# A change to a kernel

A Trainium2 kernel in Tile for eight cores. Each change is traced through the code before it is run; then its result is given, and at the end why.

## The inputs

From the reference program:

~~~python
D_MODEL = 2048
BATCH = 1
SEQ = 256
DEPTH = 1
HEAD_DIM = 128
ATTN_WIDTH = D_MODEL // 2
N_ATTN_HEADS = ATTN_WIDTH // HEAD_DIM
CONV_WIDTH = D_MODEL - ATTN_WIDTH
CONV_K = 3
IN_WIDTH = 3 * ATTN_WIDTH + 3 * CONV_WIDTH
D_FF = ((8 * D_MODEL // 3 + 255) // 256) * 256
N_MOD = 9
Q_BLOCK = 128
FFN_RES = 0.5
EPS = 1e-6
kernel_name = "hymba_stickbreak_shortconv_macaron_adaln"
_drawn_inputs = setup_float32
def setup_float32(seed: int = 0) -> dict:
    key = jax.random.key(0)
    ks = jax.random.split(key, 13)
    f32 = jnp.float32
    def nrm(k, shape, scale):
        return jax.random.normal(k, shape, f32) * scale
    return {
        "x": nrm(ks[0], (BATCH, SEQ, D_MODEL), 1.0),
        "c": nrm(ks[1], (BATCH, D_MODEL), 1.0),
        "w_ada": nrm(ks[2], (DEPTH, D_MODEL, N_MOD * D_MODEL), 0.5 * D_MODEL ** -0.5),
        "b_ada": nrm(ks[3], (DEPTH, N_MOD * D_MODEL), 0.02),
        "w1_gu": nrm(ks[4], (DEPTH, D_MODEL, 2 * D_FF), D_MODEL ** -0.5),
        "w1_down": nrm(ks[5], (DEPTH, D_FF, D_MODEL), D_FF ** -0.5),
        "w_in": nrm(ks[6], (DEPTH, D_MODEL, IN_WIDTH), D_MODEL ** -0.5),
        "q_norm_w": 1.0 + nrm(ks[7], (DEPTH, HEAD_DIM), 0.02),
        "k_norm_w": 1.0 + nrm(ks[8], (DEPTH, HEAD_DIM), 0.02),
        "conv_w": nrm(ks[9], (DEPTH, CONV_K, CONV_WIDTH), CONV_K ** -0.5),
        "w_out": nrm(ks[10], (DEPTH, D_MODEL, D_MODEL), D_MODEL ** -0.5),
        "w2_gu": nrm(ks[11], (DEPTH, D_MODEL, 2 * D_FF), D_MODEL ** -0.5),
        "w2_down": nrm(ks[12], (DEPTH, D_FF, D_MODEL), D_FF ** -0.5),
    }
def setup_float32(seed=0):
    import zlib
    import numpy as np
    out = dict(_drawn_inputs(seed))
    spreads = {}
    factors = {'q_norm_w': 28.813, 'k_norm_w': 25.244}
    for name, (base, spread) in spreads.items():
        noise = np.random.default_rng([zlib.crc32(name.encode()), seed]).standard_normal(out[name].shape)
        drawn = base * np.exp(spread * noise) if base else spread * noise
        out[name] = __import__('jax').numpy.asarray(drawn.astype(out[name].dtype))
    for name, factor in factors.items():
        out[name] = (out[name] * factor).astype(out[name].dtype)
    return out
def setup_inputs():
    return {k: jnp.asarray(v).astype(jnp.bfloat16) for k, v in setup_float32(0).items()}
~~~

## The kernel

This version passes the check below.

~~~python
from concourse import mybir, bass
from concourse.libnrt import PhysicalAddress, get_dma_mask_from_physical, logical_to_physical_core_id
from concourse.kernels.custom_comms.operand import DstId, remote_transfer
BF = mybir.dt.bfloat16
F32 = mybir.dt.float32
ACT = mybir.ActivationFunctionType
ALU = mybir.AluOpType
ET = mybir.EngineType
EPS = 1e-6
D = 2048
FF = 704
QUEUE = 800000
def input_shard_spec():
    ax = ("core_a", "core_b", "hbm")
    return {"w1_down": (None, ax, None), "w2_down": (None, ax, None), "w_in": (None, None, "core_a")}
def kernel(tc, ins, outs):
    nc = tc.nc
    out = outs[0]
    pid = None
    issued = []
    def sync(a, b):
        tc.add_manual_dep(a.ins, b.ins.name, mybir.DependencyInfo(mybir.DependencyClass.Sync, mybir.DependencyReason.DATA), reason="order")
    def dma(out, in_, after=None):
        i = nc.sync.dma_start(out=out, in_=in_)
        if after is not None:
            sync(i, after)
        size = max(out.nbytes(), 1 << 15)
        ahead = 0
        for j, n in reversed(issued):
            ahead += n
            if ahead > QUEUE:
                sync(i, j)
                break
        issued.append((i, size))
        return i
    v, s, g, pe = nc.vector, nc.scalar, nc.gpsimd, nc.tensor
    with tc.sbuf_pool(name="sb", bufs=1) as sb, tc.psum_pool(name="pp", bufs=8) as pp:
        def ps(cols=512, dt=F32):
            return pp.tile([128, cols], dt, name="ps", tag="ps")
        def T(shape, dt, name, **kw):
            return sb.tile(shape, dt, name=name, **kw)
        r_ss = [T([128, 8, 2], F32, "r_ss0")]
        r_md = T([128, 8, 4], F32, "r_md")
        bufU = [T([128, 2048], BF, f"bufU{h}") for h in range(2)]
        bufP = [T([128, 2048], BF, f"bufP{h}") for h in range(2)]
        bufH = [T([128, 2080], BF, f"bufH{h}") for h in range(2)]
        view = lambda b, f: b[:, 0:8 * f].rearrange("p (r f) -> p r f", r=8)
        r_fin = [view(bufU[i], 256) for i in range(2)]
        r_a1 = [view(bufP[h], 256) for h in range(2)]
        r_a2 = r_a1
        r_mx = r_a1
        r_h2 = [view(bufH[h], 260 - 2 * h) for h in range(2)]
        r_h3 = [view(bufH[h], 258 + 2 * h) for h in range(2)]
        r_ss = [r[:] for r in r_ss]
        recvs = r_ss + [r_md[:]] + [b[:] for b in bufU + bufP + bufH]
        w_gu = T([128, 16, 2, FF], BF, "w_gu")
        w_mx = T([128, 16, 128], BF, "w_mx")
        w_dn = T([128, 6, D], BF, "w_dn")
        xf = T([128, 16, 768], BF, "xf", tag="w_in")[:].rearrange("p a b -> p (a b)")[:, 0:2 * D].rearrange("p (h n) -> p h n", h=2)
        w_out = T([128, 16, 256], BF, "w_out")
        ada = {}
        ORDER = [1, 0, 2, 4, 3, 5, 7, 6, 8]
        brow = T([128, 256], BF, "brow")
        xin = T([128, 2, 256], BF, "xin")
        cin = T([128, 16], BF, "cin")
        cw = T([128, 2, 3], BF, "cw")
        sel = T([128, 8], F32, "sel")
        isat = T([128, 1], F32, "isat")
        qkw = T([128, 2], BF, "qkw")
        def load_ada(k):
            m = ORDER[k]
            ada[k] = T([128, 16, 256], BF, f"ada{k}", tag=f"ada{k % 3}")
            for a in range(4):
                dma(out=ada[k][:, 4 * a:4 * a + 4, :], in_=ins["w_ada"][0].rearrange("(p k) n -> p k n", k=16)[:, 4 * a:4 * a + 4, bass.ds(pid * 256 + D * m, 256)])
        def load_gu(w, pairs=range(8), after=None, small=()):
            gv = w.rearrange("(k p) n -> p k n", p=128)
            todo = list(small)
            for q in pairs:
                for hf in range(2):
                    dma(out=w_gu[:, 2 * q:2 * q + 2, hf, :], in_=gv[:, 2 * q:2 * q + 2, bass.ds(pid * FF + 5632 * hf, FF)], after=after if (q, hf) == (0, 1) else None)
                    if todo:
                        todo.pop(0)()
        def load_x(q):
            dma(out=xf[:, :, 512 * q:512 * q + 512], in_=ins["x"][0].rearrange("(h p) n -> p h n", p=128)[:, :, 512 * q:512 * q + 512])
        def mix_gu():
            for q in range(2):
                for hf in range(2):
                    v.tensor_copy(w_mx[:, 8 * q:8 * q + 8, 64 * hf:64 * hf + 64], w_gu[:, 8 * q:8 * q + 8, hf, 640:704])
        def load_dn(w, c0=0):
            for c in range(c0, 5):
                for e in range(2):
                    dma(out=w_dn[:, c, 1024 * e:1024 * e + 1024], in_=w[128 * c:128 * c + 128, 1024 * e:1024 * e + 1024])
            dma(out=w_dn[64:128, 5, :], in_=w[640:704, :])
        def load_cw(a):
            dma(out=cw[:, a, :], in_=ins["conv_w"][0].rearrange("k n -> n k")[bass.ds((pid & 3) * 256 + 128 * a, 128), :])
        small = [
            lambda: load_x(1),
            lambda: None,
            lambda: None,
            lambda: load_x(2),
            lambda: load_cw(0),
            lambda: load_x(3),
            lambda: load_cw(1),
            lambda: dma(out=qkw[:, 0:1], in_=ins["q_norm_w"].rearrange("o n -> n o")),
            lambda: dma(out=qkw[:, 1:2], in_=ins["k_norm_w"].rearrange("o n -> n o")),
            lambda: dma(out=isat[:], in_=sel[:, bass.ds(pid, 1)]),
        ]
        v.memset(brow[:], 0.0)
        v.memset(sel[:, 0:4], 1.0)
        v.memset(sel[:, 4:8], 0.0)
        v.memset(w_dn[0:64, 5, :], 0.0)
        s.dma_start(out=xf[:, :, 0:512], in_=ins["x"][0].rearrange("(h p) n -> p h n", p=128)[:, :, 0:512])
        s.dma_start(out=cin[:], in_=ins["c"][0].rearrange("(p k) -> p k", k=16))
        pid = nc.sync.partition_id()
        dma(out=xin[:], in_=ins["x"][0].rearrange("(h p) n -> p h n", p=128)[:, :, bass.ds(pid * 256, 256)])
        load_ada(0)
        dma(out=brow[0:9, :], in_=ins["b_ada"][0].rearrange("(m n) -> m n", m=9)[:, bass.ds(pid * 256, 256)])
        load_ada(1)
        def load_in(w_in):
            inv = ins["w_in"][0].rearrange("(k p) n -> p k n", p=128)
            for ty in range(3):
                for a in range(4):
                    dma(out=w_in[:, 4 * a:4 * a + 4, 256 * ty:256 * ty + 256], in_=inv[:, 4 * a:4 * a + 4, bass.ds((pid & 3) * 256 + 1024 * ty, 256)])
        def load_out():
            for a in range(4):
                dma(out=w_out[:, 4 * a:4 * a + 4, :], in_=ins["w_out"][0].rearrange("(k p) n -> p k n", p=128)[:, 4 * a:4 * a + 4, bass.ds(pid * 256, 256)])
        ident = T([128, 128], BF, "ident")
        identF = T([128, 128], F32, "identF")
        oneD = T([128, 128], BF, "oneD")
        onesF = T([128, 128], F32, "onesF")
        ones1 = T([128, 1], BF, "ones1")
        nhalf = T([128, 4], F32, "nhalf")
        maskM = T([128, 128], BF, "maskM")
        zer = T([128, 257], F32, "zer")
        s.preload_act_table(ACT.Silu)
        g.memset(identF[:], 0.0)
        g.affine_select(out=identF[:], in_=identF[:], compare_op=ALU.not_equal, fill=1.0, base=0, pattern=[[-1, 128]], channel_multiplier=1)
        g.memset(maskM[:], 0.0)
        g.affine_select(out=maskM[:], in_=maskM[:], compare_op=ALU.is_gt, fill=-1e30, base=0, pattern=[[-1, 128]], channel_multiplier=1)
        v.tensor_copy(ident[:], identF[:])
        v.memset(onesF[:], 1.0)
        v.memset(ones1[:], 1.0)
        v.memset(oneD[:], 1.0 / 128)
        v.memset(nhalf[:], -0.5)
        v.memset(zer[:], 0.0)
        v.memset(zer[:, 0:1], 1.0)
        with tc.collective(replica_groups=[list(range(8))], shared_outs=recvs, sems=24) as cc:
            semi = [0]
            def bcast(dst, src, a2a=False):
                sem = cc.sems[semi[0]]
                semi[0] += 1
                kw = dict(rearrange="R p S f -> S p R f") if a2a else dict(repeat="R p f -> S p R f")
                n = cc.remote_dma_broadcast_einops(dst, src[:], remote_sem=sem, **kw)
                return lambda: cc.wait_inc(sem, n, acquire=[dst])
            def to0(dsts, srcs):
                sems = cc.sems[semi[0]:semi[0] + len(srcs)]
                semi[0] += len(srcs)
                for arm in tc.SwitchCoreId([ET.Pool]):
                    rank = arm.logical % 8
                    p0 = logical_to_physical_core_id(arm.logical - rank, arm.node_id_4, trn_type="TRN2")
                    free = get_dma_mask_from_physical(int(arm) % 128, p0)
                    mask = sum(1 << e for e in [e for e in range(16) if free >> e & 1][:8])
                    pa = PhysicalAddress.from_phys(p0)
                    for dst, src, sem in zip(dsts, srcs, sems):
                        cc.remote_dma_fused([remote_transfer(dst_ids=[DstId(rid=pa.rid, pnc=pa.pnc)], dma_engine_mask=mask, remote_sem=sem.sem, src=src[:], dst=dst[:, rank, :])])
                    if rank == 0:
                        for dst, sem in zip(dsts, sems):
                            cc.wait_inc(sem, 64, acquire=[dst])
            with tc.manual_schedule(engines={ET.PE, ET.SP, ET.Activation, ET.DVE, ET.Pool}):
                body(nc, tc, ins, out, locals())
def body(nc, tc, ins, out, L):
    v, s, g, pe = nc.vector, nc.scalar, nc.gpsimd, nc.tensor
    T, ps, bcast, to0 = L["T"], L["ps"], L["bcast"], L["to0"]
    ident, identF, oneD, onesF, ones1, nhalf, maskM, zer = (L[k] for k in ("ident", "identF", "oneD", "onesF", "ones1", "nhalf", "maskM", "zer"))
    w_gu, w_mx, w_dn, xf, w_out, ada, ORDER, brow = (L[k] for k in ("w_gu", "w_mx", "w_dn", "xf", "w_out", "ada", "ORDER", "brow"))
    xin, cin, cw, qkw, isat = (L[k] for k in ("xin", "cin", "cw", "qkw", "isat"))
    r_ss, r_md, r_a1, r_h2, r_mx, r_h3, r_a2, r_fin = (L[k] for k in ("r_ss", "r_md", "r_a1", "r_h2", "r_mx", "r_h3", "r_a2", "r_fin"))
    mm = pe.matmul
    load_ada, load_in, load_out, load_gu, load_dn, small, bufU, sync = (L[k] for k in ("load_ada", "load_in", "load_out", "load_gu", "load_dn", "small", "bufU", "sync"))
    mix_gu = L["mix_gu"]
    cact = T([128, 16], BF, "cact")
    s.activation(cact[:], cin[:], ACT.Silu)
    def warm(n):
        p = ps()
        for _ in range(n):
            mm(p[:], lhsT=oneD[:], rhs=oneD[:].unsqueeze(1).to_broadcast([128, 4, 128]), start=True, stop=True)
    mod = {}
    def mods(k, t=None):
        m = ORDER[k]
        p = ps(2)
        for kk in range(16):
            for i in range(2):
                mm(p[:, i:i + 1], lhsT=ada[k][:, kk, 128 * i:128 * i + 128], rhs=cact[:, kk:kk + 1], start=(kk == 0 and i == 0), stop=False, skip_group_check=True)
        for i in range(2):
            last = mm(p[:, i:i + 1], lhsT=brow[:, 128 * i:128 * i + 128], rhs=ident[:, m:m + 1], start=False, stop=True, skip_group_check=True)
        if t is None:
            t = mod[m] = T([128, 2], F32, f"mod{m}")[:]
        if m in (1, 4, 7):
            v.tensor_scalar(t, p[:], 1.0, None, ALU.add)
        elif m in (2, 8):
            v.tensor_scalar(t, p[:], 0.5, None, ALU.mult)
        else:
            v.tensor_copy(t, p[:])
        return last
    X0 = T([128, 2, 256], F32, "X0", tag="Xa")
    X1 = T([128, 2, 256], F32, "X1")
    pt = ps(512, BF)
    for i in range(2):
        for h in range(2):
            pe.transpose(pt[:, 256 * i + 128 * h:256 * i + 128 * h + 128], xin[:, h, 128 * i:128 * i + 128], ident[:])
    v.tensor_copy(X0[:].rearrange("p i t -> p (i t)"), pt[:])
    def ssq_sq(k, X, halves):
        t0, t1 = 128 * halves[0], 128 * halves[-1] + 128
        sq = T([128, 2, t1 - t0], BF, f"sq{k}", tag="sq", bufs=1)
        s.activation(sq[:], X[:, :, t0:t1], ACT.Square, scale=D ** -0.5)
        return sq
    def ssq_mm(sq, dst, split=False):
        n = sq.shape[-1] // 128
        p = ps(2)
        for a in range(n):
            for i in range(2):
                mm(p[:, a:a + 1], lhsT=sq[:, i, 128 * a:128 * a + 128], rhs=ones1[:], start=(i == 0), stop=(i == 1))
        if split:
            v.tensor_scalar(dst[:, 0:1], p[:, 0:1], EPS / 8, None, ALU.add)
            v.scalar_tensor_tensor(dst[:, 1:2], p[:, 0:1], EPS / 8, dst[:, 0:1], ALU.add, ALU.subtract)
        else:
            v.tensor_scalar(dst, p[:, 0:n], EPS / 8, None, ALU.add)
    nr = {}
    def red(k, src, split=True):
        n = 1 if split else src.shape[-1]
        ms = T([128, n], F32, f"ms{k}")
        if split:
            v.tensor_reduce(ms[:], src, mybir.AxisListType.XY, ALU.add)
        else:
            v.tensor_reduce(ms[:], src.rearrange("p r n -> p n r"), mybir.AxisListType.X, ALU.add)
        r = T([128, n], F32, f"r{k}")
        g.tensor_tensor(r[:], ms[:], nhalf[:, 0:n], ALU.pow)
        nr[k] = r
    def rdg(k):
        r = nr[k]
        dg = [T([128, 128], F32, f"dg{k}_{a}", tag=f"dg{a}") for a in range(r.shape[-1])]
        for a, t in enumerate(dg):
            v.tensor_scalar(t[:], identF[:], r[:, a:a + 1], None, ALU.mult)
        nr[k] = dg
    def rmm(k, copy=True):
        p = ps(256)
        for a, t in enumerate(nr[k]):
            mm(p[:, 128 * a:128 * a + 128], lhsT=onesF[:], rhs=t[:], start=True, stop=True)
        if not copy:
            return p
        rs = T([128, 128], F32, f"rs{k}", tag=f"rs{(k - 1) % 2}")
        s.activation(rs[:], p[:, 0:128], ACT.Copy)
        return rs
    def hred(k, src):
        red(k, src[:, :, -2:])
    hs = {}
    def hs1(k, h, X, sc, n):
        hb = T([128, 2 * n + 2], BF, f"hb{k}", tag=f"hb{h}")
        hv = hb[:, 0:2 * n].rearrange("p (i t) -> p i t", i=2)
        x = X[:, :, 128 * h:128 * h + 128]
        sq = ssq_sq(k, X, [h])
        s.activation(hv[:, 0, 0:128], x[:, 0, :], ACT.Copy, scale=sc[:, 0:1])
        v.tensor_scalar(hv[:, 1, 0:128], x[:, 1, :], sc[:, 1:2], None, ALU.mult)
        hs[k] = hb, hv, sq, n
    def hs_sh(k, sh):
        v.tensor_copy(hs[k][1][:, :, 128:129], sh.rearrange("p (i o) -> p i o", o=1))
    def hs2(k, dst):
        hb, hv, sq, n = hs[k]
        ssq_mm(sq, hb[:, 2 * n:2 * n + 2], True)
    def hs3(k, dst):
        return bcast(dst, hs[k][0])
    def hk(buf, n, kc):
        return buf[:, kc // 2, n * (kc % 2):n * (kc % 2) + n]
    ss0 = T([128, 2], F32, "ss0")
    ssq_mm(ssq_sq(0, X0, [0, 1]), ss0[:])
    w = bcast(r_ss[0], ss0)
    md = T([128, 4], F32, "md")
    mods(0, md[:, 0:2])
    w()
    red(0, r_ss[0], False)
    R = nr[0]
    def xn(q):
        for h in range(2):
            a = xf[:, h, 512 * q:512 * q + 512]
            if q and h:
                s.activation(a, a, ACT.Copy, scale=R[:, h:h + 1])
            else:
                v.tensor_scalar(a, a, R[:, h:h + 1], None, ALU.mult)
    px = [None] * 4
    def xt(q):
        px[q] = [ps(512, BF) for _ in range(2)]
        for a in range(4):
            for h in range(2):
                o = 256 * (a // 2) + 128 * h
                pe.transpose(px[q][a % 2][:, o:o + 128], xf[:, h, 512 * q + 128 * a:512 * q + 128 * a + 128], ident[:])
    def h1(kc):
        return bufU[kc // 8][:, 256 * (kc % 8):256 * (kc % 8) + 256]
    def xh(q):
        for a in range(4):
            kc = 4 * q + a
            sc, sh = r_md[:, kc // 2, kc % 2:kc % 2 + 1], r_md[:, kc // 2, 2 + kc % 2:3 + kc % 2]
            p = px[q][a % 2][:, 256 * (a // 2):256 * (a // 2) + 256]
            if a % 2:
                s.activation(h1(kc), p, ACT.Identity, scale=sc, bias=sh)
            else:
                v.tensor_scalar(h1(kc), p, sc, sh, ALU.mult, ALU.add)
    xn(0)
    warm(4)
    xt(0)
    gate = mods(1, md[:, 2:4])
    w = bcast(r_md[:], md)
    load_gu(ins["w1_gu"][0], after=gate, small=small)
    load_dn(ins["w1_down"][0])
    load_ada(2)
    load_ada(3)
    load_ada(4)
    warm(2)
    w()
    pg = [ps() for _ in range(5)]
    xh(0)
    for q in range(8):
        if q in (1, 3, 5):
            xn((q + 1) // 2)
            xt((q + 1) // 2)
            xh((q + 1) // 2)
        for hf in range(2):
            for kc in (2 * q, 2 * q + 1):
                for c in range(5):
                    mm(pg[c][:, 256 * hf:256 * hf + 256], lhsT=w_gu[:, kc, hf, 128 * c:128 * c + 128], rhs=h1(kc),
                       start=(kc == 0 and hf == 0), stop=(kc == 15), skip_group_check=True)
    w_in = T([128, 16, 768], BF, "w_in", tag="w_in")
    load_in(w_in)
    pg.append(ps())
    mix_gu()
    for kc in range(16):
        mm(pg[5][:, 0:256], lhsT=w_mx[:, kc, :], rhs=h1(kc), start=(kc == 0), stop=(kc == 15))
    act = T([128, 6, 256], BF, "act")
    v.memset(act[0:64, 5, :], 0.0)
    def glu(gp, up, dst, lo=0, src_lo=None):
        n = dst.shape[-1]
        sg = T([128, 256], F32, "sg", tag="sg", bufs=2)
        s.activation(sg[lo:128, 0:n], gp, ACT.Silu)
        v.tensor_tensor(dst, sg[lo:128, 0:n], up, ALU.mult)
    for c in range(5):
        glu(pg[c][:, 0:256], pg[c][:, 256:512], act[:, c, :])
    glu(pg[5][0:64, 0:256], pg[5][64:128, 0:256], act[64:128, 5, :], lo=64)
    dsrc = [T([128, 8, 256], BF, f"dsrc{h}") for h in range(2)]
    pq = {}
    def down_q(h, q, blocks=(0, 1, 2, 3)):
        if 0 in blocks:
            pq[h, q] = ps()
        p = pq[h, q]
        for b in blocks:
            kc = 4 * q + b
            for c in range(6):
                mm(p[:, 128 * b:128 * b + 128], lhsT=w_dn[:, c, 128 * kc:128 * kc + 128], rhs=act[:, c, 128 * h:128 * h + 128], start=(c == 0), stop=(c == 5))
        if 3 not in blocks:
            return
        o = dsrc[h][:, 2 * q:2 * q + 2, :].rearrange("p s f -> p (s f)")
        if q % 2:
            s.activation(o, p[:], ACT.Copy)
        else:
            v.tensor_copy(o, p[:])
    def sum8(recv, wait):
        wait()
        p = ps(recv.shape[-1])
        for r in range(8):
            mm(p[:], lhsT=ident[:], rhs=recv[:, r, :], start=(r == 0), stop=(r == 7))
        return p
    def resid(X, p, gain, Xp, h):
        for i in range(2):
            v.scalar_tensor_tensor(X[:, i, 128 * h:128 * h + 128], p[:, 128 * i:128 * i + 128], gain[:, i:i + 1], Xp[:, i, 128 * h:128 * h + 128], ALU.mult, ALU.add)
    s.preload_act_table(ACT.Sigmoid)
    h2w, ssw = [None, None], [None, None]
    def mid(h, w):
        p = sum8(r_a1[h], w)
        resid(X1, p, mod[2], X0, h)
    def mid1(p, h, i):
        v.scalar_tensor_tensor(X1[:, i, 128 * h:128 * h + 128], p[:, 128 * i:128 * i + 128], mod[2][:, i:i + 1], X0[:, i, 128 * h:128 * h + 128], ALU.mult, ALU.add)
    cvg = T([128, 1], F32, "cvg")
    g.tensor_scalar(cvg[:], isat[:], -1.0, 1.0, ALU.mult, ALU.add)
    cwf = T([128, 2, 3], F32, "cwf")
    g.tensor_scalar(cwf[:], cw[:], cvg[:], None, ALU.mult)
    qkf = T([128, 1], F32, "qkf")
    g.tensor_tensor(qkf[:], qkw[:, 0:1], qkw[:, 1:2], ALU.mult)
    g.tensor_scalar(qkf[:], qkf[:], 128 ** -0.5, -1.0, ALU.mult, ALU.add)
    g.tensor_scalar(qkf[:], qkf[:], isat[:], 1.0, ALU.mult, ALU.add)
    cu = T([128, 2, 258], BF, "cu")
    g.memset(cu[:, :, 0:2], 0.0)
    cdiag = T([128, 3, 2, 128], BF, "cdiag")
    for k in range(3):
        for a in range(2):
            v.tensor_scalar(cdiag[:, k, a, :], ident[:], cwf[:, a, k:k + 1], None, ALU.mult)
    kT = T([128, 2, 256], BF, "kT")
    vS = T([128, 2, 256], BF, "vS")
    p_ = T([128, 2, 258], F32, "p_")
    P = T([128, 2, 258], F32, "P")
    shw = T([128, 3, 2], F32, "shw")
    shq = T([128, 2], F32, "shq")
    st = [dict(), dict()]
    def proj(h, slot, blocks=(0, 1)):
        if slot == 0 and 0 in blocks:
            h2w[h]()
        n = 129 - h
        if 0 in blocks:
            st[h][slot] = ps()
        p = st[h][slot]
        for kc in range(16):
            for a in blocks:
                mm(p[:, n * a:n * a + n], lhsT=w_in[:, kc, 256 * slot + 128 * a:256 * slot + 128 * a + 128], rhs=hk(r_h2[h], n, kc),
                   start=(kc == 0 and a == 0), stop=(kc == 15), skip_group_check=True)
    def ev(h, slot, split=False):
        d = st[h]
        n = 129 - h
        pv = d[slot][:, 0:2 * n].rearrange("p (a t) -> p a t", a=2)
        if h == 0:
            v.tensor_copy(shw[:, slot, :].rearrange("p (a o) -> p a o", o=1), pv[:, :, 128:129])
            if slot == 0:
                v.tensor_scalar(shq[:], shw[:, 0, :], qkf[:], None, ALU.mult)
        t = T([128, 2, 128], F32, f"t{h}{slot}", tag=f"t{slot}")
        d["t"] = t
        v.tensor_tensor(t[:], pv[:, :, 0:128], d["R"][:].unsqueeze(1).to_broadcast([128, 2, 128]), ALU.mult)
        if slot == 0:
            qT = T([128, 2, 128], BF, f"qT{h}")
            sq = T([128, 2, 128], BF, f"sqq{h}", tag="sqq")
            for a in range(2):
                s.activation(sq[:, a, :], t[:, a, :], ACT.Square, bias=shw[:, 0, a:a + 1])
            for a in range(2):
                s.activation(qT[:, a, :], t[:, a, :], ACT.Identity, scale=qkf[:], bias=shq[:, a:a + 1])
            d.update(qT=qT, sqq=sq)
        elif slot == 1:
            sq = T([128, 2, 128], BF, f"sqk{h}", tag="sqk")
            for a in range(2):
                s.activation(sq[:, a, :], t[:, a, :], ACT.Square, bias=shw[:, 1, a:a + 1])
            d.update(sqk=sq)
            if not split:
                ev1b(h)
    def ev1a(h):
        ev(h, 1, True)
    def ev1b(h):
        d = st[h]
        kk = T([128, 2, 128], F32, f"kk{h}", tag="kk")
        for a in range(2):
            v.tensor_scalar(kk[:, a, :], d["t"][:, a, :], shw[:, 1, a:a + 1], None, ALU.add)
        d.update(kk=kk)
    def ev2a(h):
        ev(h, 2)
    def ev2b(h):
        d = st[h]
        vT = T([128, 2, 128], BF, f"vT{h}")
        for a in range(2):
            s.activation(vT[:, a, :], d["t"][:, a, :], ACT.Identity, bias=shw[:, 2, a:a + 1])
        d.update(vT=vT)
    def ev2c(h):
        d = st[h]
        vT = d["vT"]
        v.tensor_tensor(cu[:, :, 2 + 128 * h:130 + 128 * h], d["kk"][:], vT[:], ALU.mult)
    def qn1(h):
        d = st[h]
        p = ps(4)
        for e, sq in enumerate((d["sqq"], d["sqk"])):
            for a in range(2):
                mm(p[:, 2 * e + a:2 * e + a + 1], lhsT=sq[:, a, :], rhs=oneD[:, 0:1], start=True, stop=True)
        d["np"] = p
    def qn1b(h):
        d = st[h]
        p = d["np"]
        ms = T([128, 4], F32, f"msk{h}")
        v.tensor_scalar(ms[:], p[:, 0:4], EPS, None, ALU.add)
        rq = T([128, 6], F32, f"rq{h}")
        g.tensor_tensor(rq[:, 0:4], ms[:], nhalf[:, 0:4], ALU.pow)
        g.tensor_scalar(rq[:, 4:6], rq[:, 0:2], -1.0, None, ALU.mult)
        d.update(rq=rq)
    def qdg(h):
        d = st[h]
        d["dg"] = [T([128, 128], F32, f"dgk{h}{a}", tag=f"dg{a}") for a in range(2)]
        for a in range(2):
            v.tensor_scalar(d["dg"][a][:], identF[:], d["rq"][:, 2 + a:3 + a], None, ALU.mult)
    def qmm(h):
        d = st[h]
        d["qp"] = p = ps(256)
        for a in range(2):
            mm(p[:, 128 * a:128 * a + 128], lhsT=onesF[:], rhs=d["dg"][a][:], start=True, stop=True)
    def kTm(h):
        d = st[h]
        v.tensor_tensor(kT[:, :, 128 * h:128 * h + 128], d["kk"][:], d["qp"][:].rearrange("p (a t) -> p a t", a=2), ALU.mult)
    def vtr(h):
        d = st[h]
        p = ps(256, BF)
        for a in range(2):
            pe.transpose(p[:, 128 * a:128 * a + 128], d["vT"][:, a, :], ident[:])
        d["vp"] = p
    def vtc(h):
        p = st[h]["vp"]
        s.activation(vS[:, :, 128 * h:128 * h + 128], p[:].rearrange("p (a t) -> p a t", a=2), ACT.Copy)
    def zz1(h):
        d = st[h]
        N = 128 * (h + 1)
        z = ps()
        d.update(z=z)
        d.update(sg=T([128, 2, 256], F32, f"sz{h}", tag="sz"), at=T([128, 2, 256], BF, f"at{h}", tag="at"))
        g.memset(p_[:, :, N:N + 1], 0.0)
        for a in range(2):
            mm(z[:, 256 * a + N - 128:256 * a + N], lhsT=ident[:], rhs=maskM[:], start=(a == 0), stop=False, skip_group_check=True)
            mm(z[:, 256 * a:256 * a + N], lhsT=d["qT"][:, a, :], rhs=kT[:, a, 0:N], start=False, stop=True, skip_group_check=True)
    def zz2(h, a):
        d = st[h]
        N = 128 * (h + 1)
        zv = d["z"][:, 256 * a:256 * a + N]
        s.activation(p_[:, a, 0:N], zv, ACT.Sigmoid, scale=d["rq"][:, 4 + a:5 + a])
        s.activation(d["sg"][:, a, 0:N], zv, ACT.Sigmoid, scale=d["rq"][:, a:a + 1])
    def zz3(h, a):
        N = 128 * (h + 1)
        v.tensor_tensor_scan(P[:, a, 1:N + 1][:, ::-1], p_[:, a, 1:N + 1][:, ::-1], zer[:, 0:N], 0.0, ALU.mult, ALU.add)
    def zz4(h, a):
        d = st[h]
        N = 128 * (h + 1)
        v.tensor_tensor(d["at"][:, a, 0:N], d["sg"][:, a, 0:N], P[:, a, 1:N + 1], ALU.mult)
    def zz(h):
        zz1(h)
        for a in range(2):
            zz2(h, a)
            zz3(h, a)
            zz4(h, a)
    def conv(h):
        d = st[h]
        p = ps(256)
        for a in range(2):
            for k in range(3):
                mm(p[:, 128 * a:128 * a + 128], lhsT=cdiag[:, k, a, :], rhs=cu[:, a, k + 128 * h:k + 128 + 128 * h], start=(k == 0), stop=(k == 2))
        d["cp"] = p
    def convy(h):
        d = st[h]
        y = T([128, 256], F32, f"y{h}", tag="y")
        v.tensor_tensor(y[:], d["cp"][:], d["qT"][:].rearrange("p a t -> p (a t)"), ALU.mult)
        d.update(y=y)
    def aT(h):
        d = st[h]
        pa = ps(512, BF)
        for a in range(2):
            for b in range(h + 1):
                pe.transpose(pa[:, 256 * a + 128 * b:256 * a + 128 * b + 128], d["at"][:, a, 128 * b:128 * b + 128], ident[:])
        d["pa"] = pa
    def aTc(h):
        d = st[h]
        pa = d["pa"]
        t_ = T([128, 2, 256], BF, f"aT{h}", tag="aT")
        N = 128 * (h + 1)
        v.tensor_copy(t_[:, :, 0:N], pa[:].rearrange("p (a s) -> p a s", a=2)[:, :, 0:N])
        d.update(aT=t_)
    def av(h):
        d = st[h]
        po = ps(256)
        for a in range(2):
            for b in range(h + 1):
                mm(po[:, 128 * a:128 * a + 128], lhsT=vS[:, a, 128 * b:128 * b + 128], rhs=d["aT"][:, a, 128 * b:128 * b + 128], start=(b == 0), stop=(b == h))
        ob = T([128, 256], BF, f"ob{h}")
        v.scalar_tensor_tensor(ob[:], po[:], isat[:], d["y"][:], ALU.mult, ALU.add)
        d["w"] = bcast(r_mx[h], ob)
    h3w, ss3 = [None, None], [None, None]
    X2 = T([128, 2, 256], F32, "X2", tag="Xa")
    po = {}
    def outp(h):
        st[h]["w"]()
        po[h] = ps(256)
        for kc in range(16):
            for i in range(2):
                mm(po[h][:, 128 * i:128 * i + 128], lhsT=w_out[:, kc, 128 * i:128 * i + 128], rhs=r_mx[h][:, kc // 2, 128 * (kc % 2):128 * (kc % 2) + 128],
                   start=(kc == 0 and i == 0), stop=(kc == 15), skip_group_check=True)
    def x2(h, i):
        v.scalar_tensor_tensor(X2[:, i, 128 * h:128 * h + 128], po[h][:, 128 * i:128 * i + 128], mod[5][:, i:i + 1], X1[:, i, 128 * h:128 * h + 128], ALU.mult, ALU.add)
    for q in range(4):
        pq[0, q] = ps()
    def dnA(c, kc):
        mm(pq[0, kc // 4][:, 128 * (kc % 4):128 * (kc % 4) + 128], lhsT=w_dn[:, c, 128 * kc:128 * kc + 128], rhs=act[:, c, 0:128],
           start=(c == 0 and kc % 4 == 0), stop=(c == 5), skip_group_check=True)
    for c in range(4):
        for kc in range(16):
            dnA(c, kc)
    for q in range(4):
        for c in (4, 5):
            for kc in range(4 * q, 4 * q + 4):
                dnA(c, kc)
        o = dsrc[0][:, 2 * q:2 * q + 2, :].rearrange("p s f -> p (s f)")
        if q % 2:
            s.activation(o, pq[0, q][:], ACT.Copy)
        else:
            v.tensor_copy(o, pq[0, q][:])
    wA = bcast(r_a1[0], dsrc[0], a2a=True)
    mods(2)
    load_ada(5)
    down_q(1, 0)
    down_q(1, 1)
    mods(3)
    load_ada(6)
    mid(0, wA)
    hs1(1, 0, X1, mod[4], 129)
    down_q(1, 2, (0, 1))
    mods(4)
    load_out()
    load_gu(ins["w2_gu"][0], range(2))
    load_ada(7)
    load_gu(ins["w2_gu"][0], range(2, 8))
    hs2(1, r_h2[0])
    hs_sh(1, mod[3])
    h2w[0] = hs3(1, r_h2[0])
    down_q(1, 2, (2, 3))
    down_q(1, 3)
    wB = bcast(r_a1[1], dsrc[1], a2a=True)
    warm(3)
    proj(0, 0, (0,))
    hred(1, r_h2[0])
    rdg(1)
    st[0]["R"] = rmm(1)
    proj(0, 0, (1,))
    ev(0, 0)
    pB = sum8(r_a1[1], wB)
    mid1(pB, 1, 0)
    mid1(pB, 1, 1)
    hs1(2, 1, X1, mod[4], 128)
    warm(2)
    proj(0, 1)
    ev1a(0)
    hs2(2, r_h2[1])
    h2w[1] = hs3(2, r_h2[1])
    ev1b(0)
    qn1(0)
    qn1b(0)
    proj(0, 2)
    qdg(0)
    qmm(0)
    kTm(0)
    ev2a(0)
    zz1(0)
    zz2(0, 0)
    zz2(0, 1)
    proj(1, 0)
    zz3(0, 0)
    zz4(0, 0)
    zz3(0, 1)
    zz4(0, 1)
    ev2b(0)
    hred(2, r_h2[1])
    aT(0)
    ev2c(0)
    vtr(0)
    aTc(0)
    vtc(0)
    rdg(2)
    conv(0)
    convy(0)
    st[1]["R"] = rmm(2)
    av(0)
    ev(1, 0)
    proj(1, 1)
    ev(1, 1)
    warm(2)
    mods(5)
    load_ada(8)
    load_dn(ins["w2_down"][0])
    qn1(1)
    qn1b(1)
    warm(1)
    mods(6)
    qdg(1)
    outp(0)
    qmm(1)
    x2(0, 0)
    x2(0, 1)
    hs1(3, 0, X2, mod[7], 128)
    kTm(1)
    proj(1, 2, (0,))
    hs2(3, r_h3[0])
    h3w[0] = hs3(3, r_h3[0])
    zz1(1)
    zz2(1, 0)
    zz2(1, 1)
    proj(1, 2, (1,))
    zz3(1, 0)
    zz4(1, 0)
    ev2a(1)
    ev2b(1)
    zz3(1, 1)
    zz4(1, 1)
    ev2c(1)
    warm(3)
    act2 = act
    shg = T([128, 11], F32, "shg")
    late = T([128, 6144], F32, "late", tag="w_in")
    bufP1 = L["bufP"][1]
    G3 = late[:, 3072:3328]
    gs = T([128, 2, 256], BF, "gs")
    ones = T([128, 128], BF, "ones")
    v.memset(ones[:], 1.0)
    cactF = T([128, 16], F32, "cactF")
    v.tensor_copy(cactF[:], cact[:])
    pgs = [None, None]
    rs3 = [None, None]
    def blk(h, j):
        n, per = 128 + h, 4 - h
        return pgs[h][j // per], n * (j % per)
    def up2(h, kc):
        n = 128 + h
        if kc == 0:
            h3w[h]()
            pgs[h] = [ps() for _ in range(3 + h)]
        for j in range(10):
            p, o = blk(h, j)
            mm(p[:, o:o + n], lhsT=w_gu[:, kc, j % 2, 128 * (j // 2):128 * (j // 2) + 128], rhs=hk(r_h3[h], n, kc),
               start=(kc == 0 and o == 0), stop=(kc == 15), skip_group_check=True)
    def up2_mix(h):
        n = 128 + h
        p, o = blk(h, 10)
        for kc in range(16):
            mm(p[:, o:o + n], lhsT=w_mx[:, kc, :], rhs=hk(r_h3[h], n, kc), start=(kc == 0 and o == 0), stop=(kc == 15), skip_group_check=True)
    def shift2(qs):
        for q in qs:
            m = min(3, 11 - 3 * q)
            pv = pgs[1][q][:, 0:129 * m].rearrange("p (j t) -> p j t", t=129)
            v.tensor_copy(shg[:, 3 * q:3 * q + m].rearrange("p (j o) -> p j o", o=1), pv[:, :, 128:129])
    def glu2a(h, q):
        n, per = 128 + h, 4 - h
        tt = late[:, 1536 * h:1536 * h + 1408].rearrange("p (j t) -> p j t", t=128)
        m = min(per, 11 - per * q)
        pv = pgs[h][q][:, 0:n * m].rearrange("p (j t) -> p j t", t=n)
        v.tensor_tensor(tt[:, per * q:per * q + m, :], pv[:, :, 0:128], rs3[h][:].unsqueeze(1).to_broadcast([128, m, 128]), ALU.mult)
    def glu2b(h, c):
        tt = late[:, 1536 * h:1536 * h + 1408].rearrange("p (j t) -> p j t", t=128)
        jg, ju = (2 * c, 2 * c + 1) if c < 5 else (10, 10)
        lo = 0 if c < 5 else 64
        hi = 128 if c < 5 else 64
        sg = T([128, 256], F32, "sg", tag="sg", bufs=2)
        s.activation(sg[lo:128, 0:128], tt[0:hi, jg, :], ACT.Silu, bias=shg[0:hi, jg:jg + 1])
        v.scalar_tensor_tensor(act2[lo:128, c, 128 * h:128 * h + 128], tt[lo:128, ju, :], shg[lo:128, ju:ju + 1], sg[lo:128, 0:128], ALU.add, ALU.mult)
    LAG = 10
    for k in range(16 + LAG):
        if k < 16:
            up2(0, k)
        if k == 0:
            vtr(1)
            vtc(1)
            aT(1)
            aTc(1)
            conv(1)
            convy(1)
        if k == 1:
            av(1)
            s.preload_act_table(ACT.Silu)
            hred(3, r_h3[0])
            rdg(3)
        if k == 3:
            rs3[0] = rmm(3)
        if k == 2:
            mods(7)
        if k == 4:
            outp(1)
            x2(1, 0)
            x2(1, 1)
            hs1(4, 1, X2, mod[7], 129)
            hs_sh(4, mod[6])
        if k == 6:
            hs2(4, r_h3[1])
            h3w[1] = hs3(4, r_h3[1])
        if k >= LAG:
            up2(1, k - LAG)
        if k == LAG:
            hred(4, r_h3[1])
            rdg(4)
        if k == LAG + 1:
            rs3[1] = rmm(4)
        if k == 9:
            X2t = late[:, 4096:4608].rearrange("p (h f) -> p h f", h=2)
            px = ps()
            for h in range(2):
                for i in range(2):
                    o = 256 * h + 128 * i
                    mm(px[:, o:o + 128], lhsT=X2[:, i, 128 * h:128 * h + 128], rhs=identF[:], start=True, stop=True)
            s.activation(X2t.rearrange("p h f -> p (h f)"), px[:], ACT.Copy)
        if k == 12:
            acc = late[:, 4608:4864]
            mix_gu()
            ac2 = late[:, 4864:5120]
            v.tensor_scalar(acc, brow[:], identF[:, 8:9], None, ALU.mult)
            v.tensor_scalar(ac2, ada[8][:, 0, :], cactF[:, 0:1], None, ALU.mult)
            for kk in range(1, 16):
                a = acc if kk % 2 else ac2
                v.scalar_tensor_tensor(a, ada[8][:, kk, :], cactF[:, kk:kk + 1], a, ALU.mult, ALU.add)
            v.tensor_tensor(acc, acc, ac2, ALU.add)
            v.tensor_copy(gs[:, 0, :], acc)
            v.tensor_tensor(gs[:, 1, :], acc, gs[:, 0, :], ALU.subtract)
        if k == 15:
            up2_mix(0)
            for q in range(3):
                glu2a(0, q)
    up2_mix(1)
    shift2(range(3))
    for c in range(4):
        glu2b(0, c)
    shift2([3])
    for c in range(4, 6):
        glu2b(0, c)
    for q in range(4):
        glu2a(1, q)
    for c in range(6):
        glu2b(1, c)
    dw = []
    pd = [ps() for _ in range(4)]
    for c in range(6):
        for n in range(4):
            mm(pd[n][:], lhsT=act2[:, c, 0:128], rhs=w_dn[:, c, 512 * n:512 * n + 512], start=(c == 0), stop=(c == 5))
    for n in range(4):
        o = dsrc[0][:, 2 * n:2 * n + 2, :].rearrange("p s f -> p (s f)")
        if n % 2:
            s.activation(o, pd[n][:], ACT.Copy)
        else:
            v.tensor_copy(o, pd[n][:])
    dw.append(bcast(r_a2[0], dsrc[0], a2a=True))
    fo = [T([128, 256], BF, f"fo{h}") for h in range(2)]
    fw = []
    def fin(h, p, c0):
        n = p.shape[-1]
        t = late[:, 3328 + 256 * h + c0:3328 + 256 * h + c0 + n]
        v.tensor_tensor(t, p, G3[:, c0:c0 + n], ALU.mult)
        v.tensor_tensor(fo[h][:, c0:c0 + n], t, X2t[:, h, c0:c0 + n], ALU.add)
    wj = [w_dn[:, c, :].rearrange("p (s j f) -> p j s f", s=8, j=4) for c in range(6)]
    PIECES = [(0, 128), (128, 192), (192, 256)]
    cut = lambda b, k: b[:, 8 * PIECES[k][0]:8 * PIECES[k][1]].rearrange("p (s f) -> p s f", s=8)
    bv = [cut(dsrc[1][:].rearrange("p s f -> p (s f)"), k) for k in range(3)]
    rv = [cut(bufP1, k) for k in range(3)]
    wb = []
    for j in range(4):
        parts = [(0, 64)] if j < 3 else [(0, 32), (32, 64)]
        k = max(j - 1, 0)
        for f0, f1 in parts:
            p = ps(8 * (f1 - f0))
            for c in range(6):
                mm(p[:], lhsT=act2[:, c, 128:256], rhs=wj[c][:, j, :, f0:f1], start=(c == 0), stop=(c == 5))
            o = bv[k][:, :, 64 * (j == 1) + f0:64 * (j == 1) + f1]
            pv = p[:].rearrange("p (s f) -> p s f", s=8)
            if j == 3 and f0 == 0:
                v.tensor_copy(o, pv)
            else:
                s.activation(o, pv, ACT.Copy)
        if j == 0:
            pG = ps(256)
            for i in range(2):
                mm(pG[:], lhsT=ones[:], rhs=gs[:, i, :], start=(i == 0), stop=(i == 1))
            s.activation(G3, pG[:], ACT.Copy, scale=0.5)
            dw[0]()
            sA = late[:, 3840:4096]
            v.tensor_reduce(sA, r_a2[0].rearrange("p r f -> p f r"), mybir.AxisListType.X, ALU.add)
        if j >= 1:
            wb.append(bcast(rv[k], bv[k], a2a=True))
    fin(0, sA, 0)
    for k in range(3):
        fin(1, sum8(rv[k], wb[k])[:], PIECES[k][0])
    to0(r_fin, fo)
    with tc.If(L["pid"] == 0):
        for h in range(2):
            nc.sync.dma_start(out=out[0, 128 * h:128 * h + 128, :], in_=r_fin[h].rearrange("p r f -> p (r f)"))
~~~

## The check

Each version is built for the chip and then run in the instruction-level simulator with its race detector on. The run must end, and the outputs must be finite and agree with the reference within bounds. A version can fail by a data race, a semaphore race, a deadlock, NaN or inf, wrong values, a read of memory that it has not written, or a refusal by the build. The simulator fills memory that was never written with NaN and refuses most reads of bytes that still belong to an earlier tile. Tile gives a tile its slot at its first write; tiles of one tag take their slots in the order in which the code first writes them, while other ready work may be reordered; a deadlock over slots is found when the kernel is built.

## Change 1, to the kernel above

~~~diff
--- before.py
+++ after.py
@@ -67,11 +67,12 @@
         sel = T([128, 8], F32, "sel")
         isat = T([128, 1], F32, "isat")
         qkw = T([128, 2], BF, "qkw")
-        def load_ada(k):
+        def load_ada(k, parts=range(4), after=None):
             m = ORDER[k]
-            ada[k] = T([128, 16, 256], BF, f"ada{k}", tag=f"ada{k % 3}")
-            for a in range(4):
-                dma(out=ada[k][:, 4 * a:4 * a + 4, :], in_=ins["w_ada"][0].rearrange("(p k) n -> p k n", k=16)[:, 4 * a:4 * a + 4, bass.ds(pid * 256 + D * m, 256)])
+            if parts[0] == 0:
+                ada[k] = T([128, 16, 256], BF, f"ada{k}", tag=f"ada{k % 3}")
+            for a in parts:
+                dma(out=ada[k][:, 4 * a:4 * a + 4, :], in_=ins["w_ada"][0].rearrange("(p k) n -> p k n", k=16)[:, 4 * a:4 * a + 4, bass.ds(pid * 256 + D * m, 256)], after=after if a == parts[0] else None)
         def load_gu(w, pairs=range(8), after=None, small=()):
             gv = w.rearrange("(k p) n -> p k n", p=128)
             todo = list(small)
@@ -116,11 +117,11 @@
         load_ada(0)
         dma(out=brow[0:9, :], in_=ins["b_ada"][0].rearrange("(m n) -> m n", m=9)[:, bass.ds(pid * 256, 256)])
         load_ada(1)
-        def load_in(w_in):
+        def load_in(w_in, parts, after=None):
             inv = ins["w_in"][0].rearrange("(k p) n -> p k n", p=128)
-            for ty in range(3):
-                for a in range(4):
-                    dma(out=w_in[:, 4 * a:4 * a + 4, 256 * ty:256 * ty + 256], in_=inv[:, 4 * a:4 * a + 4, bass.ds((pid & 3) * 256 + 1024 * ty, 256)])
+            for j in parts:
+                ty, a = j // 4, j % 4
+                dma(out=w_in[:, 4 * a:4 * a + 4, 256 * ty:256 * ty + 256], in_=inv[:, 4 * a:4 * a + 4, bass.ds((pid & 3) * 256 + 1024 * ty, 256)], after=after if j == parts[0] else None)
         def load_out():
             for a in range(4):
                 dma(out=w_out[:, 4 * a:4 * a + 4, :], in_=ins["w_out"][0].rearrange("(k p) n -> p k n", p=128)[:, 4 * a:4 * a + 4, bass.ds(pid * 256, 256)])
@@ -222,7 +223,7 @@
                 mm(p[:, a:a + 1], lhsT=sq[:, i, 128 * a:128 * a + 128], rhs=ones1[:], start=(i == 0), stop=(i == 1))
         if split:
             v.tensor_scalar(dst[:, 0:1], p[:, 0:1], EPS / 8, None, ALU.add)
-            v.scalar_tensor_tensor(dst[:, 1:2], p[:, 0:1], EPS / 8, dst[:, 0:1], ALU.add, ALU.subtract)
+            return v.scalar_tensor_tensor(dst[:, 1:2], p[:, 0:1], EPS / 8, dst[:, 0:1], ALU.add, ALU.subtract)
         else:
             v.tensor_scalar(dst, p[:, 0:n], EPS / 8, None, ALU.add)
     nr = {}
@@ -252,6 +253,8 @@
         s.activation(rs[:], p[:, 0:128], ACT.Copy)
         return rs
     def hred(k, src):
+        if k == 2:
+            h2w[1]()
         red(k, src[:, :, -2:])
     hs = {}
     def hs1(k, h, X, sc, n):
@@ -266,7 +269,7 @@
         v.tensor_copy(hs[k][1][:, :, 128:129], sh.rearrange("p (i o) -> p i o", o=1))
     def hs2(k, dst):
         hb, hv, sq, n = hs[k]
-        ssq_mm(sq, hb[:, 2 * n:2 * n + 2], True)
+        return ssq_mm(sq, hb[:, 2 * n:2 * n + 2], True)
     def hs3(k, dst):
         return bcast(dst, hs[k][0])
     def hk(buf, n, kc):
@@ -312,9 +315,8 @@
     load_gu(ins["w1_gu"][0], after=gate, small=small)
     load_dn(ins["w1_down"][0])
     load_ada(2)
-    load_ada(3)
-    load_ada(4)
-    warm(2)
+    load_ada(3, (0, 1))
+    warm(3)
     w()
     pg = [ps() for _ in range(5)]
     xh(0)
@@ -329,7 +331,6 @@
                     mm(pg[c][:, 256 * hf:256 * hf + 256], lhsT=w_gu[:, kc, hf, 128 * c:128 * c + 128], rhs=h1(kc),
                        start=(kc == 0 and hf == 0), stop=(kc == 15), skip_group_check=True)
     w_in = T([128, 16, 768], BF, "w_in", tag="w_in")
-    load_in(w_in)
     pg.append(ps())
     mix_gu()
     for kc in range(16):
@@ -358,9 +359,8 @@
             return
         o = dsrc[h][:, 2 * q:2 * q + 2, :].rearrange("p s f -> p (s f)")
         if q % 2:
-            s.activation(o, p[:], ACT.Copy)
-        else:
-            v.tensor_copy(o, p[:])
+            return s.activation(o, p[:], ACT.Copy)
+        return v.tensor_copy(o, p[:])
     def sum8(recv, wait):
         wait()
         p = ps(recv.shape[-1])
@@ -398,14 +398,14 @@
     shw = T([128, 3, 2], F32, "shw")
     shq = T([128, 2], F32, "shq")
     st = [dict(), dict()]
-    def proj(h, slot, blocks=(0, 1)):
-        if slot == 0 and 0 in blocks:
+    def proj(h, slot, blocks=(0, 1), kcs=range(16)):
+        if h == 0 and slot == 0 and kcs[0] == 0:
             h2w[h]()
         n = 129 - h
-        if 0 in blocks:
+        if 0 in blocks and kcs[0] == 0:
             st[h][slot] = ps()
         p = st[h][slot]
-        for kc in range(16):
+        for kc in kcs:
             for a in blocks:
                 mm(p[:, n * a:n * a + n], lhsT=w_in[:, kc, 256 * slot + 128 * a:256 * slot + 128 * a + 128], rhs=hk(r_h2[h], n, kc),
                    start=(kc == 0 and a == 0), stop=(kc == 15), skip_group_check=True)
@@ -468,7 +468,8 @@
         ms = T([128, 4], F32, f"msk{h}")
         v.tensor_scalar(ms[:], p[:, 0:4], EPS, None, ALU.add)
         rq = T([128, 6], F32, f"rq{h}")
-        g.tensor_tensor(rq[:, 0:4], ms[:], nhalf[:, 0:4], ALU.pow)
+        g.tensor_tensor(rq[:, 2:4], ms[:, 2:4], nhalf[:, 2:4], ALU.pow)
+        g.tensor_tensor(rq[:, 0:2], ms[:, 0:2], nhalf[:, 0:2], ALU.pow)
         g.tensor_scalar(rq[:, 4:6], rq[:, 0:2], -1.0, None, ALU.mult)
         d.update(rq=rq)
     def qdg(h):
@@ -555,8 +556,9 @@
             for b in range(h + 1):
                 mm(po[:, 128 * a:128 * a + 128], lhsT=vS[:, a, 128 * b:128 * b + 128], rhs=d["aT"][:, a, 128 * b:128 * b + 128], start=(b == 0), stop=(b == h))
         ob = T([128, 256], BF, f"ob{h}")
-        v.scalar_tensor_tensor(ob[:], po[:], isat[:], d["y"][:], ALU.mult, ALU.add)
+        last = v.scalar_tensor_tensor(ob[:], po[:], isat[:], d["y"][:], ALU.mult, ALU.add)
         d["w"] = bcast(r_mx[h], ob)
+        return last
     h3w, ss3 = [None, None], [None, None]
     X2 = T([128, 2, 256], F32, "X2", tag="Xa")
     po = {}
@@ -583,107 +585,126 @@
                 dnA(c, kc)
         o = dsrc[0][:, 2 * q:2 * q + 2, :].rearrange("p s f -> p (s f)")
         if q % 2:
-            s.activation(o, pq[0, q][:], ACT.Copy)
+            last = s.activation(o, pq[0, q][:], ACT.Copy)
         else:
             v.tensor_copy(o, pq[0, q][:])
     wA = bcast(r_a1[0], dsrc[0], a2a=True)
+    load_ada(3, (2, 3), after=last)
+    load_ada(4)
+    load_in(w_in, range(3))
     mods(2)
-    load_ada(5)
     down_q(1, 0)
     down_q(1, 1)
+    mid(0, wA)
     mods(3)
-    load_ada(6)
-    mid(0, wA)
     hs1(1, 0, X1, mod[4], 129)
-    down_q(1, 2, (0, 1))
+    down_q(1, 2)
+    down_q(1, 3, (0,))
+    hs2(1, r_h2[0])
     mods(4)
-    load_out()
-    load_gu(ins["w2_gu"][0], range(2))
-    load_ada(7)
-    load_gu(ins["w2_gu"][0], range(2, 8))
-    hs2(1, r_h2[0])
     hs_sh(1, mod[3])
     h2w[0] = hs3(1, r_h2[0])
-    down_q(1, 2, (2, 3))
-    down_q(1, 3)
+    last = down_q(1, 3, (1, 2, 3))
     wB = bcast(r_a1[1], dsrc[1], a2a=True)
-    warm(3)
-    proj(0, 0, (0,))
+    load_in(w_in, range(3, 8), after=last)
+    warm(2)
+    proj(0, 0, kcs=range(12))
     hred(1, r_h2[0])
     rdg(1)
-    st[0]["R"] = rmm(1)
-    proj(0, 0, (1,))
-    ev(0, 0)
     pB = sum8(r_a1[1], wB)
     mid1(pB, 1, 0)
     mid1(pB, 1, 1)
+    st[0]["R"] = rmm(1)
     hs1(2, 1, X1, mod[4], 128)
+    proj(0, 0, kcs=range(12, 16))
+    last = hs2(2, r_h2[1])
+    h2w[1] = hs3(2, r_h2[1])
+    load_in(w_in, range(8, 12), after=last)
+    load_out()
+    load_ada(5)
+    ev(0, 0)
     warm(2)
     proj(0, 1)
+    hred(2, r_h2[1])
     ev1a(0)
-    hs2(2, r_h2[1])
-    h2w[1] = hs3(2, r_h2[1])
     ev1b(0)
+    rdg(2)
+    proj(1, 0, (0,))
     qn1(0)
     qn1b(0)
-    proj(0, 2)
+    st[1]["R"] = rmm(2)
+    proj(1, 0, (1,))
+    ev(1, 0)
+    proj(1, 1, (0,))
     qdg(0)
     qmm(0)
     kTm(0)
-    ev2a(0)
+    proj(0, 2, (0,))
     zz1(0)
     zz2(0, 0)
     zz2(0, 1)
-    proj(1, 0)
+    proj(0, 2, (1,))
     zz3(0, 0)
     zz4(0, 0)
+    ev2a(0)
+    ev2b(0)
     zz3(0, 1)
     zz4(0, 1)
-    ev2b(0)
-    hred(2, r_h2[1])
+    proj(1, 1, (1,))
+    ev2c(0)
     aT(0)
-    ev2c(0)
     vtr(0)
     aTc(0)
     vtc(0)
-    rdg(2)
+    ev1a(1)
+    proj(1, 2, (0,))
     conv(0)
     convy(0)
-    st[1]["R"] = rmm(2)
-    av(0)
-    ev(1, 0)
-    proj(1, 1)
-    ev(1, 1)
-    warm(2)
+    last = av(0)
+    load_ada(6, after=last)
+    load_gu(ins["w2_gu"][0], range(1))
+    load_ada(7)
+    load_gu(ins["w2_gu"][0], range(1, 8))
+    ev1b(1)
+    qn1(1)
+    qn1b(1)
+    proj(1, 2, (1,))
     mods(5)
     load_ada(8)
     load_dn(ins["w2_down"][0])
-    qn1(1)
-    qn1b(1)
-    warm(1)
-    mods(6)
     qdg(1)
-    outp(0)
     qmm(1)
-    x2(0, 0)
-    x2(0, 1)
-    hs1(3, 0, X2, mod[7], 128)
     kTm(1)
-    proj(1, 2, (0,))
-    hs2(3, r_h3[0])
-    h3w[0] = hs3(3, r_h3[0])
+    ev2a(1)
+    ev2b(1)
+    ev2c(1)
     zz1(1)
     zz2(1, 0)
     zz2(1, 1)
-    proj(1, 2, (1,))
+    vtr(1)
+    vtc(1)
+    outp(0)
     zz3(1, 0)
     zz4(1, 0)
-    ev2a(1)
-    ev2b(1)
     zz3(1, 1)
     zz4(1, 1)
-    ev2c(1)
-    warm(3)
+    x2(0, 0)
+    x2(0, 1)
+    aT(1)
+    aTc(1)
+    conv(1)
+    convy(1)
+    av(1)
+    mods(6)
+    hs1(3, 0, X2, mod[7], 128)
+    warm(2)
+    hs2(3, r_h3[0])
+    h3w[0] = hs3(3, r_h3[0])
+    warm(2)
+    outp(1)
+    x2(1, 0)
+    x2(1, 1)
+    hs1(4, 1, X2, mod[7], 129)
     act2 = act
     shg = T([128, 11], F32, "shg")
     late = T([128, 6144], F32, "late", tag="w_in")
@@ -732,35 +753,20 @@
         sg = T([128, 256], F32, "sg", tag="sg", bufs=2)
         s.activation(sg[lo:128, 0:128], tt[0:hi, jg, :], ACT.Silu, bias=shg[0:hi, jg:jg + 1])
         v.scalar_tensor_tensor(act2[lo:128, c, 128 * h:128 * h + 128], tt[lo:128, ju, :], shg[lo:128, ju:ju + 1], sg[lo:128, 0:128], ALU.add, ALU.mult)
-    LAG = 10
+    LAG = 4
     for k in range(16 + LAG):
         if k < 16:
             up2(0, k)
-        if k == 0:
-            vtr(1)
-            vtc(1)
-            aT(1)
-            aTc(1)
-            conv(1)
-            convy(1)
         if k == 1:
-            av(1)
             s.preload_act_table(ACT.Silu)
             hred(3, r_h3[0])
             rdg(3)
-        if k == 3:
-            rs3[0] = rmm(3)
-        if k == 2:
             mods(7)
-        if k == 4:
-            outp(1)
-            x2(1, 0)
-            x2(1, 1)
-            hs1(4, 1, X2, mod[7], 129)
             hs_sh(4, mod[6])
-        if k == 6:
             hs2(4, r_h3[1])
             h3w[1] = hs3(4, r_h3[1])
+        if k == 2:
+            rs3[0] = rmm(3)
         if k >= LAG:
             up2(1, k - LAG)
         if k == LAG:
@@ -776,7 +782,7 @@
                     o = 256 * h + 128 * i
                     mm(px[:, o:o + 128], lhsT=X2[:, i, 128 * h:128 * h + 128], rhs=identF[:], start=True, stop=True)
             s.activation(X2t.rearrange("p h f -> p (h f)"), px[:], ACT.Copy)
-        if k == 12:
+        if k == 15:
             acc = late[:, 4608:4864]
             mix_gu()
             ac2 = late[:, 4864:5120]
~~~

### Trace

1. Diff in order.
- `load_ada` gains `parts`/`after`, with the tile made only when `parts[0] == 0`. `load_in` takes a list of j in 0..11.
- `ssq_mm`, `hs2`, `down_q` and `av` return an instruction.
- `hred(2)` calls `h2w[1]()`, and `proj` now waits only for h == 0. `proj` gains `kcs`.
- The early loads shrink: ada3 is halved, and ada4 and `load_in` move later.
- `qn1b` splits its pow in two.
- The middle schedule is rewritten. Tags touched: t0-2, kk, sqq, sqk, dg0/1, rs0/1, sz, at, aT, y, sq, hb0/1, ada0-2, w_in, Xa, ps.
- The tail sets `LAG = 4`, moves head-1 work and `hs1(4)` ahead of the loop, and moves `mix_gu` from k == 12 to 15.

2. Weight coverage of `w_in`. The loads are `range(3)`, `range(3, 8)` and `range(8, 12)`, so j 0..11 each occur once. j 0..2 give slot 0, kc 0..11, which is what `proj(0, 0, kcs=range(12))` reads. j = 3 gives kc 12..15, issued before `proj(0, 0, kcs=range(12, 16))`. j 4..7 precede `proj(0, 1)`, and j 8..11 precede `proj(0, 2, (0,))`. Each read has its DMA earlier in the code. The `w_in` slot is first written at j = 0, when the x transposes that read `xf` are already in the code; `late` comes after `proj(1, 2)`.

3. Could an `after=` name a missing or later instruction? The first `last` ends at q = 3, the ACT copy. `down_q(1, 3, (1, 2, 3))` contains 3 and returns the ACT copy; the `(0,)` call returns None, but its value is unused. `hs2(2)` returns the `scalar_tensor_tensor` since `split` is True. `av(0)` returns its final one. All are earlier in code than the DMA. None needs a DMA issued behind it on SP: `hs2(2)` needs j = 3 at most through PE order, and that was issued before. No cycle forms.

4. ada tags. ada0 holds k 0, 3, 6; ada1 holds 1, 4, 7; ada2 holds 2, 5, 8. `load_ada(3, (0, 1))` makes the tile and `(2, 3)` fills the same one. `mods(2)` precedes load 5, `mods(3)` load 6, `mods(4)` load 7, and `mods(5)` load 8. Values: `mods(2)` gives mod[2] before `mid(0)`; `mods(3)` gives mod[4] before `hs1(1)`; `mods(4)` gives mod[3] before `hs_sh(1)`. `mods(5)` gives mod[5] before `x2(0, 0)`; `mods(6)` gives mod[7] before `hs1(3)`. `mods(7)` gives mod[6], one line before `hs_sh(4, mod[6])`. No modulation is read before it exists.

5. Does any consumer of `r_h2[1]` run without a wait, now that `proj(1, ...)` has none? `hred(2, r_h2[1])` executes `h2w[1]()` with `acquire=[dst]`, and it stands before `proj(1, 0, (0,))`. `h2w[1]` is assigned by `hs3(2)` just earlier. For `r_h2[0]`, `proj(0, 0, kcs=range(12))` has kcs[0] = 0 and waits; the second call has 12 and does not wait again. Each increment is waited for once.

6. Remote overwrite of shared receive buffers. bufH[0]: `hs3(3)` overwrites `r_h2[0]` on all cores. Its data needs `outp(0)`, which waits for mx0 from every core. Each mx0 needs `vS`, hence `ev2a(0)` and both blocks of `proj(0, 2)`; PE starts and completes matmuls in program order, so slots 0 and 1 are done. `hred(1)` feeds R, which the same data uses. bufH[1]: `hs3(4)` needs X2 half 1, hence `outp(1)` and mx1 from all, and so `ev2a(1)` and R of `hred(2)`. bufP[0]: mx0 follows receipt of every h2[0], each sent after that core's `mid(0)`. bufP[1]: mx1 follows every h2[1], sent after `mid1(pB, ...)`. The ordering chains survive the move.

7. Single-slot tags, in new code order.
- sqq/sqk: `qn1(0)` reads before `ev(1, 0)` and `ev1a(1)` write.
- t1: `ev1b(0)` precedes `ev1a(1)`. `d["t"]` between `ev1a(1)` and `ev1b(1)` is untouched, since no other `ev(1, ...)` lies there.
- kk: `ev2c(0)` precedes `ev1b(1)`.
- dg0: rdg(1), rmm(1), rdg(2), rmm(2), qdg(0), qmm(0), qdg(1), qmm(1), rdg(3) at k = 1, rmm(3) at k = 2, rdg(4) at k = 4: each read before the next write.
- rs0 is rmm(1) then rmm(3); rs1 is rmm(2) then rmm(4); the last reads, `ev2a(0)` and `ev2a(1)`, come before.
- sz/at/aT/y: all head-0 readers end by `av(0)`, and the head-1 writers follow.
- sq: `hs2(3)` precedes `hs1(4)`.

No slot is asked for ahead of its previous tile's last reader.

8. PSUM with LAG = 4, eight banks. `up2(0, 0)` takes 3. At k = 1, `mods(7)` and `hs2(4)` take short ones, and k = 2 takes rmm(3). At k = 4 `up2(1, 0)` adds 4, so 7 are held. rmm(4) at k = 5 takes the eighth and ACT copies it out; `px` at k = 9 then reuses that one, read by ACT. Peak is 8, with no ninth live. Would strict rotation break it? The old code's rmm(3) was the ninth tile after `pgs[0]`, still held until k = 15, so slots come from those free. After the loop, `glu2a(0)` has freed three banks and `glu2a(1)` four before `pd`. In the middle section, at most about five are live (proj(1, 1), proj(0, 2), z and transients).

9. Accumulation flags. `proj` starts only at kc == 0, a == 0. That clears the bank's bits on the written quadrants, so block 1, run later without start, overwrites first and then adds, as the Trainium skill's PSUM page describes. The `kcs` split keeps the same tile, and stop is at kc 15. Work placed between goes to other tiles.

10. Tail. At k = 15 `mix_gu()` is in the block before `up2_mix(0)`, so `w_mx` holds w2 columns when read; w2_gu is loaded by `range(1)` plus `range(1, 8)`, all pairs. `gs` is complete before `pG`. `hs3(4)` at k = 1 precedes `up2(1, 0)` at k = 4, which waits. `X2t` at k = 9 has both X2 halves. `hs_sh(4)` fills column 128 before `hs3(4)`.

11. `qn1b`: two GpSimd pows on SBUF columns 2:4 and 0:2, then the negation reads 0:2; 4:6, 2:4 and 0:2 all have writers before `zz2` and `qdg`. All operands are SBUF, so GpSimd may take them. Semaphores: 16 of the 24 are used, unchanged.

12. The forecast is a pass. The riskiest new access is `proj(1, 0)` reading `r_h2[1]` without its own wait, closed by `h2w[1]()` in `hred` ahead of it. Next is the full PSUM pool at k = 5 and 9, which fits exactly.

Verdict before the run: it passes the check (chance of passing: 88 in 100).

### Result

The version passed the check.

## Why change 1 passed

A near version failed with a data race:

~~~text
concourse.bass_interp.WorkerRaceCondition: Worker process crashed during simulation: 1 (exit code 1), 2 (exit code 1), 3 (exit code 1), 4 (exit code 1), 5 (exit code 1), 6 (exit code 1), 7 (exit code 1), 8 (exit code 1)
Worker 1 raised bass_rust.RaceCondition: Multi-core race on bufH1_107: prior op issued by core 0, current op issued by core 0 (detected on core 0)
READ(bufH1_107) without proper synchronization with prior op WRITE(bufH1_107) that updates collective_5_88 to 2, but this READ only waited on collective_5_88 >= 0.
[cut]
~~~

From that version to this one:

~~~diff
--- before.py
+++ after.py
@@ -254,4 +254,6 @@
         return rs
     def hred(k, src):
+        if k == 2:
+            h2w[1]()
         red(k, src[:, :, -2:])
     hs = {}
@@ -398,5 +400,5 @@
     st = [dict(), dict()]
     def proj(h, slot, blocks=(0, 1), kcs=range(16)):
-        if slot == 0 and 0 in blocks and kcs[0] == 0:
+        if h == 0 and slot == 0 and kcs[0] == 0:
             h2w[h]()
         n = 129 - h
~~~

The weak spot is the first read of `r_h2[1]`. The old schedule ran `proj(1, 0)` before `hred(2, r_h2[1])`, so the call of `h2w[h]()` inside `proj` covered both. The new schedule puts `hred(2, r_h2[1])` first, right after `proj(0, 1)`. Only `h2w[1]()` under `if k == 2:` now precedes that `v.tensor_reduce`.

The deciding rule comes from the tools' settled facts: `cc.wait_inc(sem, n, acquire=[dst])` holds no engine, and makes this core's later accesses of `dst` wait for the count. An access traced before it gets no wait.

The near version lacks that call and keeps `if slot == 0 and 0 in blocks and kcs[0] == 0:`, so its wait for head 1 comes only in `proj(1, 0, (0,))`. Its run reports a READ of `bufH1_107` that "only waited on collective_5_88 >= 0" against a WRITE that brings the semaphore to 2, which is one sender's share of a push. Counting the `bcast` calls, `hs3(2, r_h2[1])` takes index 5. The printed part of the message does not name the reading instruction, but the two versions differ in no other lines, and in the near version the reduce in `hred(2)` is the only read of `r_h2[1]` traced before `proj(1, 0, (0,))` announces the count.

With the call in `hred`, `proj`'s test becomes `h == 0`, so the count is announced once and covers `proj(1, 0)`, `proj(1, 1)` and `proj(1, 2)`.

On a chip. No chip run of this version is shown, and a pass in the simulator leaves that open.

The trace in hindsight. The forecast was right. Step 5 decided it: it found `h2w[1]()` in `hred`, placed it before `proj(1, 0, (0,))`, and saw that `proj` no longer waits for head 1.

Step 8 is false in "the ninth tile after pgs[0]": after those three banks the old code takes `vtr`, `aT`, `conv`, `av`, `mods(7)` and then `rmm(3)`, so it is the sixth after them, the ninth only counting them. The inference against strict rotation stands. Step 8's "about five" for the middle was an estimate.

Step 11's 16 of 24 recounts correctly. The pass settles the full PSUM pool, the single-slot tags and the new `after=` edges for the build and the simulator.

To carry over. When a schedule change moves a reader of a remotely written buffer ahead of the call that held the buffer's `cc.wait_inc`, find the new first reader in code order and check that the acquire is announced before it.
